# A change to a kernel

A Trainium2 kernel in Tile for eight cores. Each change is traced through the code before it is run; then its result is given, and at the end why.

## The inputs

From the reference program:

~~~python
D_MODEL = 1024
BATCH = 1
SEQ = 1024
DEPTH = 1
HEAD_DIM = 64
BLOCK_Q = 128
N_SB_HEADS = 4
DIL_PATTERNS = ((128, 1), (512, 4), (2048, 16))
N_DIL_GROUPS = len(DIL_PATTERNS)
N_DIL_HEADS = 4
N_FOX_HEADS = 4
N_DIFF_HEADS = 4
DIFF_QK_DIM = HEAD_DIM // 2
N_BRANCH = 4
BRANCH_WIDTH = 4 * HEAD_DIM
D_FF = 4 * D_MODEL
RMS_EPS = 1e-6
N_ALIBI = N_DIL_GROUPS * N_DIL_HEADS + N_DIFF_HEADS
SB_W = N_SB_HEADS * HEAD_DIM
DIL_W = N_DIL_GROUPS * N_DIL_HEADS * HEAD_DIM
FOX_W = N_FOX_HEADS * HEAD_DIM
DIFF_QK_W = N_DIFF_HEADS * 2 * DIFF_QK_DIM
DIFF_V_W = N_DIFF_HEADS * HEAD_DIM
GATE_W = N_BRANCH * D_MODEL
SPLIT_SIZES = (SB_W,) * 3 + (DIL_W,) * 3 + (FOX_W,) * 3 + (N_FOX_HEADS,) + (DIFF_QK_W, DIFF_QK_W, DIFF_V_W) + (GATE_W,)
D_IN = sum(SPLIT_SIZES)
SPLIT_OFFSETS = tuple(sum(SPLIT_SIZES[:i + 1]) for i in range(len(SPLIT_SIZES) - 1))
kernel_name = 'hybrid_gated_four_mixer_decoder'
_drawn_inputs = setup_float32
def setup_float32(seed: int = 0) -> dict:
    key = jax.random.key(0)
    ks = jax.random.split(key, 16)
    nrm = lambda k, shape, scale: jax.random.normal(k, shape, jnp.float32) * scale
    return {
        'x': nrm(ks[0], (BATCH, SEQ, D_MODEL), 1.0),
        'mix_norm_g': 1.0 + nrm(ks[1], (DEPTH, D_MODEL), 0.05),
        'w_in': nrm(ks[2], (DEPTH, D_MODEL, D_IN), D_MODEL ** -0.5),
        'b_forget': jax.random.uniform(ks[3], (DEPTH, N_FOX_HEADS), jnp.float32, 1.0, 4.0),
        'lambda_q1': nrm(ks[4], (DEPTH, DIFF_QK_DIM), 0.1),
        'lambda_k1': nrm(ks[5], (DEPTH, DIFF_QK_DIM), 0.1),
        'lambda_q2': nrm(ks[6], (DEPTH, DIFF_QK_DIM), 0.1),
        'lambda_k2': nrm(ks[7], (DEPTH, DIFF_QK_DIM), 0.1),
        'diff_norm_g': 1.0 + nrm(ks[8], (DEPTH, HEAD_DIM), 0.05),
        'w_branch': nrm(ks[9], (DEPTH, N_BRANCH, BRANCH_WIDTH, D_MODEL), BRANCH_WIDTH ** -0.5),
        'w_out': nrm(ks[10], (DEPTH, D_MODEL, D_MODEL), D_MODEL ** -0.5),
        'mlp_norm_g': 1.0 + nrm(ks[11], (DEPTH, D_MODEL), 0.05),
        'w_up': nrm(ks[12], (DEPTH, D_MODEL, D_FF), D_MODEL ** -0.5),
        'w_down': nrm(ks[13], (DEPTH, D_FF, D_MODEL), D_FF ** -0.5),
        'final_norm_g': 1.0 + nrm(ks[14], (D_MODEL,), 0.05),
    }
def setup_float32(seed=0):
    import zlib
    import numpy as np
    out = dict(_drawn_inputs(seed))
    spreads = {}
    factors = {'lambda_k1': 3.351, 'lambda_q2': 6.506, 'lambda_k2': 6.227, 'diff_norm_g': 2.957}
    for name, (base, spread) in spreads.items():
        noise = np.random.default_rng([zlib.crc32(name.encode()), seed]).standard_normal(out[name].shape)
        drawn = base * np.exp(spread * noise) if base else spread * noise
        out[name] = __import__('jax').numpy.asarray(drawn.astype(out[name].dtype))
    for name, factor in factors.items():
        out[name] = (out[name] * factor).astype(out[name].dtype)
    return out
def setup_inputs():
    return {k: jnp.asarray(v).astype(jnp.bfloat16) for k, v in setup_float32(0).items()}
~~~

## The kernel

This version passes the check below. Parts that the changes do not touch are left out, as marked.

~~~python
import numpy as np
import ml_dtypes
from concourse import mybir, bass
from concourse.replica_groups import get_dma_mask_from_physical, logical_to_physical_core_id
from concourse.libnrt import PhysicalAddress
AF = mybir.ActivationFunctionType
AL = mybir.AluOpType
AX = mybir.AxisListType
BF = mybir.dt.bfloat16
F32 = mybir.dt.float32
NEG = -1.0e30
KB = 1024
MASKS = ["Z0", "Z1", "Z2", "SC0", "Z3", "Z4", "Z5", "SC1", "TC0", "TC1", "ST0", "ST1", "SN0", "SN1",
         "D0S", "D0S_", "D0S__", "D0T", "D0T_", "D0T__", "D1Sp", "D1Sd", "D1Td", "D1Tp", "D2T", "D2S",
         "UGE", "UOX", "UXO", "MONE"]
MI = {n: i for i, n in enumerate(MASKS)}
def _bf(a):
    return np.asarray(a, dtype=np.float32).astype(ml_dtypes.bfloat16)
def _masks():
    out = np.zeros((2, 128, len(MASKS), 128), np.float32)
    a = np.arange(128)
    row, col = a[:, None], a[None, :]
    for r in range(2):
        def put(n, v):
            out[r, :, MI[n], :] = v
        def neg(ok):
            return np.where(ok, 0.0, NEG)
# ... lines 28 to 55 left out
def _pieces(v):
    v = np.asarray(v, np.float64)
    hi = v.astype(ml_dtypes.bfloat16).astype(np.float64)
    mid = (v - hi).astype(ml_dtypes.bfloat16).astype(np.float64)
    lo = (v - hi - mid).astype(ml_dtypes.bfloat16).astype(np.float64)
    return [hi, mid, lo]
# ... lines 62 to 85 left out
def _f32c():
    out = np.zeros((128, 132), np.float32)
    out[:, 0:128] = np.eye(128)
    out[0:4, 128:132] = np.triu(np.ones((4, 4)), 1)
    return out
def input_shard_spec():
    return {}
def kernel(tc, ins, outs):
    nc = tc.nc
    pe, act, dve, pool, sp = nc.tensor, nc.scalar, nc.vector, nc.gpsimd, nc.sync
    ET = mybir.EngineType
    GROUP = [list(range(8))]
# ... lines 98 to 105 left out
    DS = 32 ** -0.5
    with tc.sbuf_pool(name="cst", bufs=1) as cp, tc.sbuf_pool(name="main", bufs=1) as mp, \
            tc.psum_pool(name="ps", bufs=1) as pp:
        def bank(shape, dt=F32, name="T", tag="T"):
            return pp.tile(shape, dt, name=name, tag=tag, bufs={"T": 3, "O": 2, "gp": 1, "S": 2}[tag])
        def mt(shape, dt, name, off, bufs=1, tag=None):
            return mp.tile(shape, dt, name=name, tag=tag or name, bufs=bufs, offset=int(off * KB))
        xt = mt([128, 4, 1024], BF, "xt", 0)
        idt = cp.tile([128, 128], BF, name="idt")
        ident = idt[:]
        gT = cp.tile([128, 8], BF, name="gT")
        W = mt([128, 8, 14, 64], BF, "W", 16)
        WV = mt([128, 8, 257], BF, "WV", 30)
        WG = mt([128, 8, 768], BF, "WG", 42.25)
# ... lines 120 to 125 left out
        def xload(j):
            sp.dma_start(out=xt[:, j, :], in_=xv[bass.ds(pr, 1), j].rearrange("o i d -> (o i) d"))
        for j in range(2):
            xload(j)
        def wcol(dst, base):
            sp.dma_start(out=dst, in_=w_in[:, :, bass.ds(ph * 64 + base, 64)])
        for s, base in enumerate((512, 2304, 3584, 4356)):
            wcol(WV[:, :, s * 64:(s + 1) * 64], base)
# ... lines 134 to 139 left out
        QA = mt([128, 5, 512], BF, "QA", 74.25)
        SBQ = mt([64, 512], BF, "SBQ", 80.25)
        KA = mt([128, 8, 512], BF, "KA", 66.25)
        SBK = mt([64, 2, 512], BF, "SBK", 81.25)
        mk = cp.tile([128, len(MASKS), 128], BF, name="mk")
        def M(n, w=1):
            return mk[:, MI[n]:MI[n] + w, :].rearrange("p m c -> p (m c)")
# ... lines 147 to 156 left out
        bfg = cp.tile([128, 1], BF, name="bfg")
        sp.dma_start(out=bfg[:], in_=ins["b_forget"][0:1, bass.ds(ph, 1)].broadcast_to([128, 1]))
        fc = cp.tile([128, 132], F32, name="fc")
        sp.dma_start(out=fc[:], in_=c_f[:, :])
        identf, upper = fc[:, 0:128], fc[0:4, 128:132]
        ab = cp.tile([4, 2], F32, name="ab")
        sp.dma_start(out=ab[:], in_=c_ab[bass.ds(pr, 1)].rearrange("a o c -> (a o) c").broadcast_to([4, 2]))
        zero = cp.tile([128, 512], BF, name="zero")
        man = tc.manual_schedule(engines={ET.PE, ET.Activation, ET.DVE, ET.Pool, ET.SP})
        man.__enter__()
        pool.memset(zero[:], 0.0)
        def spin(n):
            for m in range(n):
                pe.matmul(bank([128, 512], name="spin", tag=("O", "gp")[m % 2])[:], lhsT=zero[:, 0:128], rhs=zero[:], start=True, stop=True)
        spin(14)
        mhalf = cp.tile([128, 8], F32, name="mhalf")
        pool.memset(mhalf[:], -0.5)
        warm = cp.tile([128, 1], F32, name="warm")
        act.activation(warm[:], mhalf[:, 0:1], AF.Square)
        Vt = mt([128, 8, 4, 66], BF, "Vt", 83.25)
        pool.memset(Vt[:], 1.0)
        V12 = mt([128, 2, 4, 66], BF, "V12", 87.5)
        pool.memset(V12[:], 1.0)
        pool.memset(mk[:, 0:3], 0.0)
        pool.memset(mk[:, 4:7], 0.0)
        hT = mt([128, 8, 512], BF, "hT", 34.25)
        gF = cp.tile([128, 8], F32, name="gF")
        dve.tensor_copy(gF[:], gT[:])
        ss = cp.tile([128, 4], F32, name="ss")
        rs = cp.tile([128, 4], F32, name="rs")
        fl = cp.tile([128, 8], F32, name="fl")
        def square(t):
            sq = mt([128, 1024], BF, "sq", 120.75, bufs=2)
            act.activation(sq[:], xt[:, t, :], AF.Square, accum_out=ss[:, t:t + 1])
        def stat(t):
            dve.tensor_scalar(ss[:, t:t + 1], ss[:, t:t + 1], 1.0 / 1024, 1e-6, AL.mult, AL.add)
            pool.tensor_tensor(rs[:, t:t + 1], ss[:, t:t + 1], mhalf[:, 0:1], AL.pow)
        def scale(t):
            dve.tensor_scalar(xt[:, t, :], xt[:, t, :], rs[:, t:t + 1], None, AL.mult)
            ta = bank([128, 5, 128], BF, name="ta")
            tb = bank([128, 3, 128], BF, name="tb", tag="S")
            for k in range(8):
                pe.transpose(ta[:, k, :] if k < 5 else tb[:, k - 5, :], xt[:, t, k * 128:(k + 1) * 128], ident)
            return ta, tb
        def evac(t, tp):
            c = slice(t * 128, (t + 1) * 128)
            dve.tensor_tensor(hT[:, 0:5, c], tp[0][:], gT[:, 0:5].unsqueeze(2).broadcast_to([128, 5, 128]), AL.mult)
            for k in range(5, 8):
                act.activation(hT[:, k, c], tp[1][:, k - 5, :], AF.Copy, scale=gF[:, k:k + 1])
        def vproj(t):
            pv = bank([128, 257], name="pv", tag="O")
            for k in range(8):
                pe.matmul(pv[:], lhsT=hT[:, k, t * 128:(t + 1) * 128], rhs=WV[:, k, :],
                          start=k == 0, stop=k == 7)
            act.activation(Vt[:, t, :, 0:64], pv[:, 0:256].rearrange("p (m c) -> p m c", c=64), AF.Copy)
            act.activation(fl[:, t:t + 1], pv[:, 256:257], AF.Copy)
        tps = {}
        def khalf(ps, t0):
            c = slice(t0 * 128, t0 * 128 + 256)
            for k in range(8):
                pe.matmul(ps[:, c], lhsT=W[:, k, 2:4, :].rearrange("p s c -> p (s c)"), rhs=hT[:, k, c],
                          start=k == 0 and t0 == 0, stop=k == 7, skip_group_check=True)
# ... lines 219 to 241 left out
        def proj(slots, tag="T"):
            ps = bank([128, 512], name="pj", tag=tag)
            for k in range(8):
                pe.matmul(ps[:], lhsT=W[:, k, 2 * slots:2 * slots + 2, :].rearrange("p s c -> p (s c)"), rhs=hT[:, k, :],
                          start=k == 0, stop=k == 7)
            return ps
        def perm(ap, c):
            return ap.rearrange("p (m c) -> p c m", c=c)
        SBKf = SBK[:].rearrange("p a c -> p (a c)")
        KF = KA[:].rearrange("p s c -> p (s c)")
        spt = mt([128, 8, 512], BF, "spt", 88.75)
        def zstep(S):
            j0 = S % 4
            w = 512 - 128 * j0
            z = bank([128, 512], name="z", tag="O")
            pe.matmul(z[:, 0:w], lhsT=SBKf[:, S * 128:(S + 1) * 128], rhs=SBQ[:, j0 * 128:512], start=True, stop=True)
            s = spt[:, S, 0:w]
            act.activation(s, z[:, 0:w], AF.Softplus)
            pool.tensor_tensor(s[:, 0:128], s[:, 0:128], M(f"ST{S // 4}"), AL.mult)
        ps = kps
        act.activation(SBK[:, 0, :], ps[0:64, :], AF.Copy)
        act.activation(KA[0:64, 0, :], ps[64:128, :], AF.Copy)
        ps = proj(3, "S")
# ... lines 265 to 269 left out
        with tc.collective(replica_groups=GROUP, shared_outs=[m[0] for m in moves], sems=1, stream="pair") as cc:
            for arm in tc.SwitchCoreId([ET.Pool], n=512):
                peer = logical_to_physical_core_id(arm.logical ^ 1, arm.node_id_4)
                pa = PhysicalAddress.from_phys(peer, node_id=arm.node_id_4)
                mask = get_dma_mask_from_physical(int(arm) % 128, peer)
                for dst, src in moves:
                    cc.remote_dma(dst, src, remote_sem=cc.sems[0], pid=pa.pnc, routing_id=pa.rid, dma_engine_mask=mask)
            cc.wait_inc(cc.sems[0], 16 * len(moves), acquire=[m[0] for m in moves])
        pool.memset(WG[0:1, 0, 0:1], 0.0)
        sp.dma_start(out=WG[:], in_=w_in[:, :, bass.ds(ph * 1024 + 4612, 768)])
        sp.dma_start(out=WG2[:], in_=w_in[:, :, bass.ds(ph * 1024 + 5380, 256)])
        lamv = cp.tile([128, 4, 32], BF, name="lamv")
        for n, nm_ in enumerate(("lambda_q1", "lambda_k1", "lambda_q2", "lambda_k2")):
            sp.dma_start(out=lamv[:, n, :], in_=ins[nm_][0:1, :].broadcast_to([128, 32]))
        dg = cp.tile([128, 64], BF, name="dg")
        sp.dma_start(out=dg[:], in_=ins["diff_norm_g"][0:1, :].broadcast_to([128, 64]))
        g2T = cp.tile([128, 8], BF, name="g2T")
        sp.dma_start(out=g2T[:], in_=ins["mlp_norm_g"][0].rearrange("(k p) -> p k", p=128))
        xl = cp.tile([128, 1024], BF, name="xl")
        sp.dma_start(out=xl[:], in_=ins["x"][0, bass.ds(pid * 128, 128), :])
        nm = cp.tile([128, 6, 4], BF, name="nm")
        nmp = cp.tile([128, 3, 2, 2], BF, name="nmp")
        junk = cp.tile([128, 512], BF, name="junk")
        tm = cp.tile([128, 12], F32, name="tm")
        MZ = M("Z0", 8).rearrange("p (o c) -> p o c", o=2)
        def masked_max(out, scores, mask, init=3.0e38):
            n = [int(v) for v in scores.shape[1:]]
            jk = junk[:, 0:int(np.prod(n))]
            if len(n) == 2:
                jk = jk.rearrange("p (a b) -> p a b", a=n[0])
            dve.tensor_tensor_reduce(jk, scores, mask, -1.0, init, AL.add, AL.min, out)
        def maxrow(slot, tag="T"):
            mr = bank([1, 512], name="mr", tag=tag)
            for j in range(4):
                pe.matmul(mr[0:1, j * 128:(j + 1) * 128], lhsT=nm[:, slot, j:j + 1], rhs=ident, start=True, stop=True)
            return mr
        def smax_diff():
            for j in range(4):
                w = (j + 1) * 128
                m = MZ[:, :, 512 - w:512]
                for part in range(1 if j < 2 else 2):
# ... lines 311 to 318 left out
                    for c in range(2):
# ... lines 320 to 324 left out
                        else:
                            masked_max(q_, tiles[c][:, 0:w], m[:, 1], t_)
                    yield
        def setmax_diff():
            mrs = [maxrow(1), maxrow(2)]
            act.activation(QA[32:33, 4, :], mrs[0][0:1, :], AF.Copy)
            dve.tensor_copy(QA[96:97, 4, :], mrs[1][0:1, :])
        ps = proj(0)
        act.activation(SBQ[:], ps[0:64, :], AF.Copy, scale=0.125)
        act.activation(QA[0:64, 0, :], ps[64:128, :], AF.Copy, scale=0.125)
        ps = proj(2)
# ... lines 336 to 340 left out
        ps = proj(4)
# ... lines 342 to 347 left out
        nbf = cp.tile([128, 1], F32, name="nbf")
        pool.tensor_scalar(nbf[:], bfg[:], -1.0, None, AL.mult)
        fsp = cp.tile([128, 8], F32, name="fsp")
        act.activation(fsp[:], fl[:], AF.Softplus, scale=-1.0, bias=nbf[:])
        ps = proj(5)
        dve.tensor_copy(KA[0:64, 4, :].rearrange("p (c m) -> p c m", c=2), perm(ps[0:64, :], 2))
        act.activation(KA[0:64, 5, :].rearrange("p (c m) -> p c m", c=8), perm(ps[64:128, :], 8), AF.Copy)
        next(sdiff)
        zstep(4)
        zstep(5)
        next(sdiff)
        ftp = bank([4, 2, 128], F32, name="ftp", tag="gp")
        for o in range(2):
            pe.matmul(ftp[:, o, :], lhsT=fsp[:, 4 * o:4 * o + 4], rhs=identf, start=True, stop=True)
        fo = cp.tile([4, 2, 128], F32, name="fo")
        fg = cp.tile([4, 128], F32, name="fg")
        fcum = cp.tile([4, 128], F32, name="fcum")
        fone = cp.tile([4, 128], F32, name="fone")
        pool.memset(fone[:], 1.0)
        dve.tensor_copy(fo[:], ftp[:])
        pool.tensor_tensor(fg[:], fo[:, 0, :], fo[:, 1, :], AL.add)
        dve.tensor_tensor_scan(fcum[:], fone[:], fg[:], 0.0, AL.mult, AL.add)
        ps = proj(6)
        VT = mt([128, 512], BF, "VT", 96.75)
        act.activation(VT[0:64, :].rearrange("p (c m) -> p c m", c=2), perm(ps[0:64, :], 2), AF.Copy)
        act.activation(VT[64:128, :].rearrange("p (c m) -> p c m", c=8), perm(ps[64:128, :], 8), AF.Copy)
        next(sdiff)
        zstep(6)
        zstep(7)
        warm = cp.tile([1, 1], F32, name="warm")
        act.activation(warm[:], fone[0:1, 0:1], AF.Exp)
        off2 = (None, 0, 384, 640)
        foff = cp.tile([4, 1], F32, name="foff")
        cn = cp.tile([4, 2, 128], F32, name="cn")
        pc = cp.tile([4, 3, 2, 128], BF, name="pc")
        def cumulate():
            fof = bank([4, 1], name="fof")
            pe.matmul(fof[:], lhsT=upper, rhs=fcum[:, 127:128], start=True, stop=True)
            dve.tensor_copy(foff[:], fof[:])
            dve.tensor_scalar(fcum[:], fcum[:], foff[:], None, AL.add)
            for o in range(2):
                dve.scalar_tensor_tensor(cn[:, o, :], fo[:, 1 - o, :], ab[:, o:o + 1], fcum[:], AL.mult, AL.add)
            yield
            for n in range(3):
                pool.tensor_copy(pc[:, n], cn[:])
                if n < 2:
                    pool.tensor_tensor(cn[:], cn[:], pc[:, n], AL.subtract)
                for o in range(2):
                    sp.dma_start(out=KA[65 + n:66 + n, 2 * o, :].rearrange("p (j c) -> p j c", c=128), in_=pc[:, n, o, :])
                yield
        wo = mt([128, 8, 1024], BF, "wo", 126.75)
        wov = ins["w_out"][0].rearrange("(k p) d -> p k d", p=128)
        sp.dma_start(out=wo[:, 0:4], in_=wov[:, 0:4])
        mrow = cp.tile([1, 512], F32, name="mrow")
        Y = mt([128, 4, 4, 64], BF, "Y", 118.75)
        rec = cp.tile([128, 4, 4], F32, name="rec")
        G = mt([128, 8, 6, 64], BF, "G", 102.75)
        def smax_dense(slot, ks):
            for j in range(4):
                w = (j + 1) * 128
                m = MZ[:, :, 512 - w:512]
                S = None
                for o in range(2):
                    if S is None or j >= 2:
                        S, c = bank([128, 512], name="S", tag="S"), 0
                    k0 = (ks + 2 * o) * 512
                    pe.matmul(S[:, c:c + w], lhsT=QA[0:71, slot, j * 128:(j + 1) * 128], rhs=KF[0:71, k0:k0 + w],
                              start=c == 0, stop=o == 1 or j >= 2, skip_group_check=True)
                    c += w
                    if j < 2:
                        if o == 1:
                            masked_max(nm[:, slot, j:j + 1], S[:, 0:c].rearrange("p (o c) -> p o c", o=2), m)
                    elif o == 0:
                        masked_max(tm[:, 8 + j:9 + j], S[:, 0:w], m[:, 0])
                    else:
                        masked_max(nm[:, slot, j:j + 1], S[:, 0:w], m[:, 1], tm[:, 8 + j:9 + j])
                    if j >= 2 or o == 1:
                        yield
        def setmax(slot):
            mr = maxrow(slot)
            act.activation(QA[64:65, slot, :], mr[0:1, :], AF.Copy)
        def smax_dil():
            for j in range(4):
                S = bank([128, 512], name="S", tag="S")
                f0 = 0 if j else 64
                view = S[:, 0:384].rearrange("p (o c) -> p o c", o=2)[:, :, f0:192]
                keys = KA[0:71, 1:4:2, :][:, :, max(0, 128 * j - 64):128 * j + 128]
                mask = M("D0S", 3).rearrange("p (o c) -> p o c", o=2)[:, :, f0:192]
                pe.matmul(view, lhsT=QA[0:71, 1, j * 128:(j + 1) * 128], rhs=keys, start=True, stop=False,
                          skip_group_check=True)
                pe.matmul(S[:, 384:512], lhsT=QA[0:71, 3, j * 128:(j + 1) * 128],
                          rhs=KA[0:71, 5, j * 128:(j + 1) * 128], start=False, stop=True, skip_group_check=True)
                masked_max(nm[:, 3, j:j + 1], view, mask)
                masked_max(nm[:, 5, j:j + 1], S[:, 384:512], M("D2S"))
                yield
                c, b = j // 2, j % 2
                w = (b + 1) * 128
                S = bank([128, 512], name="S", tag="S")
                pe.matmul(S[:, 0:w], lhsT=QA[0:71, 2, j * 128:(j + 1) * 128],
                          rhs=KA[0:71, 4, c * 256:c * 256 + w], start=True, stop=True)
                masked_max(nm[:, 4, j:j + 1], S[:, 0:w], M("D1Sp", 2)[:, 256 - w:256])
                yield
        def setmax_dil():
            m0, m1, m2 = maxrow(3), maxrow(4, "S"), maxrow(5, "S")
            act.activation(mrow[:], m0[0:1, :], AF.Copy)
            dve.tensor_tensor(mrow[:].rearrange("o (m c) -> o m c", c=2), mrow[:].rearrange("o (m c) -> o m c", c=2),
                              m1[0:1, :].rearrange("o (c m) -> o m c", c=2), AL.min)
            dve.tensor_tensor(mrow[:].rearrange("o (m c) -> o m c", c=8), mrow[:].rearrange("o (m c) -> o m c", c=8),
                              m2[0:1, :].rearrange("o (c m) -> o m c", c=8), AL.min)
            dve.tensor_copy(QA[64:65, 1, :], mrow[:])
            act.activation(QA[64:65, 2, :].rearrange("o (c m) -> o c m", c=2), perm(mrow[:], 2), AF.Copy)
            dve.tensor_copy(QA[64:65, 3, :].rearrange("o (c m) -> o c m", c=8), perm(mrow[:], 8))
        def newP():
            return mt([128, 512], BF, "PT", 96.75, bufs=6)
        def pv_dense(O, P, S, mix, n):
            j0 = S % 4
            for j in range(j0, 4):
                pe.matmul(O[:, j, 0:n], lhsT=P[:, (j - j0) * 128:(j - j0 + 1) * 128], rhs=Vt[:, S, mix, 0:n],
                          start=S == 0 and j == j0, stop=False, skip_group_check=True)
        pend = []
        def drain(n):
            while len(pend) > n:
                pend.pop(0)()
        def pipelined(order, score, value, done=None, lag=3):
            for S in order:
                P = score(S)
                pend.append(lambda S=S, P=P: value(S, P))
                if S == order[-1] and done is not None:
                    pend.append(done)
                drain(lag)
                yield
        def attn_dense(slot, ks, mix, O, done):
            def score(S):
                j0 = S % 4
                w = 512 - 128 * j0
                T = bank([128, 512])
                pe.matmul(T[:, 0:w], lhsT=KA[0:71, ks + 2 * (S // 4), j0 * 128:(j0 + 1) * 128],
                          rhs=QA[0:71, slot, j0 * 128:512], start=True, stop=False)
                pe.matmul(T[:, 0:128], lhsT=ident, rhs=M(f"TC{S // 4}"), start=False, stop=True)
                P = newP()
                act.activation(P[:, 0:w], T[:, 0:w], AF.Exp)
                return P
            return pipelined(range(8), score, lambda S, P: pv_dense(O(), P, S, mix, 65), done)
        def attn_diff(Os, done):
            def score(S):
                j0 = S % 4
                w = 512 - 128 * j0
                Ts = [bank([128, 512]) for c in range(2)]
                for c in range(2):
                    rows = slice(64 * c, 64 * c + 36)
                    pe.matmul(Ts[c][:, 0:w], lhsT=KA[rows, 6 + S // 4, j0 * 128:(j0 + 1) * 128],
                              rhs=QA[rows, 4, j0 * 128:512], start=True, stop=False)
                Ps = []
                for c in range(2):
                    pe.matmul(Ts[c][:, 0:128], lhsT=ident, rhs=M(f"TC{S // 4}"), start=False, stop=True)
                    P = newP()
                    act.activation(P[:, 0:w], Ts[c][:, 0:w], AF.Exp)
                    Ps.append(P)
                return Ps
            def value(S, Ps):
                for c in range(2):
                    pv_dense(Os[c](), Ps[c], S, 3, 65)
            return pipelined(range(8), score, value, done, 2)
        def attn_sb(O, done):
            def score(S):
                j0 = S % 4
                w = 512 - 128 * j0
                T = bank([128, 512])
                pe.matmul(T[:, 0:w], lhsT=SBKf[:, S * 128:(S + 1) * 128], rhs=SBQ[:, j0 * 128:512], start=True, stop=False)
                pe.matmul(T[:, 0:128], lhsT=ident, rhs=M(f"SN{S // 4}"), start=False, stop=False)
                o = S // 4
                for o2 in range(2):
                    tri = "UGE" if o2 == o else "UXO" if o == 0 else "UOX"
                    pe.matmul(T[:, 0:w], lhsT=M(tri), rhs=spt[:, 4 * o2 + j0, 0:w], start=False, stop=j0 == 3 and o2 == 1)
                if j0 < 3:
                    pe.matmul(T[:, 128:w], lhsT=M("MONE"), rhs=sp2[:, off2[j0 + 1]:off2[j0 + 1] + w - 128],
                              start=False, stop=True)
                P = newP()
                act.activation(P[:, 0:w], T[:, 0:w], AF.Exp)
                return P
            return pipelined((0, 4, 1, 5, 2, 6, 3, 7), score, lambda S, P: pv_dense(O(), P, S, 0, 64), done)
        def attn_dil(OD, done):
            def score0(S):
                j0, o = S % 4, S // 4
                w = 192 if j0 < 3 else 128
                T = bank([128, 512], tag="ST"[S % 2])
                pe.matmul(T[:, 0:w], lhsT=KA[0:71, 1 + 2 * o, j0 * 128:(j0 + 1) * 128],
                          rhs=QA[0:71, 1, j0 * 128:j0 * 128 + w], start=True, stop=True)
                dve.tensor_tensor(T[:, 0:w], T[:, 0:w], M("D0T", 3)[:, o * 192:o * 192 + w], AL.add)
                P = newP()
                act.activation(P[:, 0:w], T[:, 0:w], AF.Exp)
                return P
            def score1(b):
                w = 256 if b % 2 == 0 else 128
                T = bank([128, 512], tag="ST"[b % 2])
                pe.matmul(T[:, 0:w], lhsT=KA[0:71, 4, b * 128:(b + 1) * 128], rhs=QA[0:71, 2, b * 128:b * 128 + w],
                          start=True, stop=False, skip_group_check=True)
                pe.matmul(T[:, 256:384], lhsT=KA[0:71, 5, b * 128:(b + 1) * 128], rhs=QA[0:71, 3, b * 128:(b + 1) * 128],
                          start=False, stop=True, skip_group_check=True)
                P = newP()
                dst, src, cap = P[:, 0:384], T[:, 0:384], M("D1Td", 3)
                if w == 128:
                    dst, src = (v[:, 0:512].rearrange("p (a c) -> p a c", a=2)[:, :, 0:128] for v in (P, T))
                    cap = mk[:, MI["D1Td"]:MI["D1Td"] + 3:2, :]
                dve.tensor_tensor(src, src, cap, AL.add)
                act.activation(dst, src, AF.Exp)
                return P
            def value(s, P):
                D = OD()
                if s < 8:
                    j0 = s % 4
                    w = 192 if j0 < 3 else 128
                    pe.matmul(D[0:65, j0 * 128:j0 * 128 + w], lhsT=Vt[:, s, 1, 0:65], rhs=P[:, 0:w],
                              start=s == 0, stop=False, skip_group_check=True)
                    return
                b = s - 8
                c, mb = b // 2, b % 2
                w = 256 if mb == 0 else 128
                od1 = D[0:65, :].rearrange("v (m c) -> v c m", c=2)
                od2 = D[0:65, :].rearrange("v (m c) -> v c m", c=8)
                pe.matmul(od1[:, c, mb * 128:mb * 128 + w], lhsT=V12[:, 0, b, 0:65], rhs=P[:, 0:w],
                          start=False, stop=False, skip_group_check=True)
                pe.matmul(od2[:, 2 * b:2 * b + 2, :], lhsT=V12[:, 1, b, 0:65], rhs=P[:, 256:384],
                          start=False, stop=b == 3, skip_group_check=True)
            return pipelined(range(12), lambda s: score0(s) if s < 8 else score1(s - 8), value, done)
        def gates():
            for d in range(6):
                gp = bank([128, 512], name="gate", tag="O" if d in (1, 5) else "gp")
                for k in range(8):
                    pe.matmul(gp[:], lhsT=WG[:, k, d * 128:(d + 1) * 128], rhs=hT[:, k, :], start=k == 0, stop=k == 7)
                    if k == 7:
                        act.activation(G[:, :, d, :], gp[:].rearrange("p (s i) -> p s i", s=8), AF.Tanh, scale=0.5)
                    if k % 2 == 1:
                        yield
        gate = gates()
        class Lazy:
            def __init__(self, shape, name, tag="O"):
                self.a, self.t = (shape, name, tag), None
            def __call__(self):
                if self.t is None:
                    self.t = bank(self.a[0], name=self.a[1], tag=self.a[2])
                return self.t
        def fill(n):
            for _ in range(n):
                next(gate, None)
        def run(main, sides, fills):
            for n, _ in enumerate(main):
                for side in sides:
                    next(side, None)
                fill(int(fills[n]))
            for side in sides:
                for _ in side:
                    pass
        def bc(ap):
            return ap.unsqueeze(2).broadcast_to([128, 4, 64])
        def smax_then_set(slot, ks):
            yield
            yield from smax_dense(slot, ks)
            setmax(slot)
            yield
        cum = cumulate()
        fill(1)
        next(cum)
        next(sdiff)
        next(cum)
        fill(1)
        next(sdiff)
        fill(3)
        for _ in cum:
            pass
        sp2 = mt([128, 768], BF, "sp2", 108.75)
        for j in range(1, 4):
            w = 512 - 128 * j
            pool.tensor_tensor(sp2[:, off2[j]:off2[j] + w], spt[:, j, 0:w], spt[:, 4 + j, 0:w], AL.add)
        for j in (2, 1):
            nxt = sp2[:, off2[j + 1]:off2[j + 1] + 384 - 128 * j]
            dst = sp2[:, off2[j] + 128:off2[j] + 512 - 128 * j]
            pool.tensor_tensor(dst, dst, nxt, AL.add)
        sp.dma_start(out=wo[:, 4:8], in_=wov[:, 4:8])
        wbr = mt([128, 2, 4, 1024], BF, "wbr", 142.75)
        wbv = ins["w_branch"][0].rearrange("(t u) (h c) d -> u c t h d", t=2, h=4)
        for u in range(2):
            for t in range(2):
                sp.dma_start(out=wbr[u * 64:(u + 1) * 64, t], in_=wbv[u, :, t])
        g3 = cp.tile([128, 1024], BF, name="g3")
        sp.dma_start(out=g3[:], in_=ins["final_norm_g"].rearrange("(o d) -> o d", o=1).broadcast_to([128, 1024]))
        wupv = ins["w_up"][0].rearrange("(k p) (f c) -> f p k c", p=128, c=512)
        wdnv = ins["w_down"][0].rearrange("(f q p) d -> f p q d", p=128, q=4)
        wup, wdn = [None] * 8, [None] * 8
        for f, off in ((5, 158.75), (6, 166.75), (0, 0), (1, 8), (2, 16), (3, 24), (4, 58.25)):
            wup[f] = mt([128, 8, 512], BF, f"wup{f}", off)
            sp.dma_start(out=wup[f][:], in_=wupv[f])
        vtp = bank([128, 4, 128], BF, name="vtp")
        for b in range(4):
            pe.transpose(vtp[:, b, :], VT[:, b * 128:(b + 1) * 128], ident)
        fill(3)
        setmax_diff()
        act.activation(V12[:, 0, :, 0:64], vtp[:, :, 0:64], AF.Copy)
        act.activation(V12[:, 1, :, 0:64], vtp[:, :, 64:128], AF.Copy)
        fill(2)
        lp = cp.tile([128, 2, 32], F32, name="lp")
        pool.tensor_tensor(lp[:], lamv[:, 0:4:2, :], lamv[:, 1:4:2, :], AL.mult)
        ls = cp.tile([128, 2], F32, name="ls")
        dve.tensor_reduce(ls[:], lp[:], AX.X, AL.add)
        le = cp.tile([128, 2], F32, name="le")
        act.activation(le[:], ls[:], AF.Exp)
        nlam = cp.tile([128, 1], F32, name="nlam")
        pool.tensor_tensor(nlam[:], le[:, 1:2], le[:, 0:1], AL.subtract)
        pool.tensor_scalar(nlam[:], nlam[:], -0.2, None, AL.add)
        dg8 = cp.tile([128, 64], F32, name="dg8")
        pool.tensor_scalar(dg8[:], dg[:], 0.8, None, AL.mult)
        df = cp.tile([128, 4, 64], F32, name="df")
        df2 = cp.tile([128, 4, 64], F32, name="df2")
        dss = cp.tile([128, 4], F32, name="dss")
        O1 = Lazy([128, 4, 66], "O1")
        O2 = Lazy([128, 4, 66], "O2")
        OF = Lazy([128, 4, 66], "OF")
        OD = Lazy([66, 512], "OD", "gp")
        OS = Lazy([128, 4, 66], "OS")
        def done1():
            dve.reciprocal(rec[:, 0, :], O1()[:, :, 64])
            dve.tensor_tensor(df[:], O1()[:, :, 0:64], bc(rec[:, 0, :]), AL.mult)
        def done2():
            dve.reciprocal(rec[:, 1, :], O2()[:, :, 64])
            dve.tensor_scalar(rec[:, 1, :], rec[:, 1, :], nlam[:], None, AL.mult)
            dve.tensor_tensor(df2[:], O2()[:, :, 0:64], bc(rec[:, 1, :]), AL.mult)
        def diff_tail():
            dve.tensor_tensor(df[:], df[:], df2[:], AL.add)
            yield
            pool.tensor_tensor(df2[:], df[:], df[:], AL.mult)
            yield
            dve.tensor_reduce(dss[:], df2[:], AX.X, AL.add)
            dve.tensor_scalar(dss[:], dss[:], 1.0 / 64, 1e-6, AL.mult, AL.add)
            pool.tensor_tensor(dss[:], dss[:], mhalf[:, 0:4], AL.pow)
            yield
            dve.tensor_tensor(df[:], df[:], bc(dss[:]), AL.mult)
            yield
            dve.tensor_tensor(Y[:, :, 3, :], df[:], dg8[:].unsqueeze(1).broadcast_to([128, 4, 64]), AL.mult)
        def donef():
            dve.reciprocal(rec[:, 3, :], OF()[:, :, 64])
            dve.tensor_tensor(Y[:, :, 2, :], OF()[:, :, 0:64], bc(rec[:, 3, :]), AL.mult)
        odS = mt([65, 512], F32, "odS", 120.75)
        def doned():
            dve.tensor_copy(odS[:], OD()[0:65, :])
        def done12():
            done1()
            done2()
        run(attn_diff([O1, O2], done12), [smax_then_set(0, 0)], "11111111")
        run(attn_dense(0, 0, 2, OF, donef), [smax_dil()], "11111100")
        fill(24)
        GR = mt([128, 8, 6, 64], BF, "GR", 110.75)
        with tc.collective(replica_groups=GROUP, shared_outs=[GR[:]], sems=1, stream="gate") as cc:
            inc = cc.remote_dma_broadcast_einops(GR[:], G[:], remote_sem=cc.sems[0], rearrange="R p S d i -> S p R d i")
            cc.wait_inc(cc.sems[0], inc, acquire=[GR[:]])
        G2 = mt([128, 8, 2, 64], BF, "G2", 42.25)
        GR2 = mt([128, 8, 2, 64], BF, "GR2", 116.75)
        def last_gates():
            for d in range(2):
                gp = bank([128, 512], name="gate", tag=("O", "T")[d])
                for k in range(8):
                    pe.matmul(gp[:], lhsT=WG2[:, k, d * 128:(d + 1) * 128], rhs=hT[:, k, :], start=k == 0, stop=k == 7)
                    if k == 7:
                        act.activation(G2[:, :, d, :], gp[:].rearrange("p (s i) -> p s i", s=8), AF.Tanh, scale=0.5)
                    if k % 2 == 1:
                        yield
        last = last_gates()
        yp = {}
        ysT = mt([128, 8, 2, 64], BF, "ysT", 122.75)
        def ytrans(t):
            yp[t] = bank([128, 512], BF, name="yp", tag="S")
            for j in range(4):
                pe.transpose(yp[t][:, j * 128:(j + 1) * 128], Y[:, j, 2 * t:2 * t + 2, :].rearrange("p u c -> p (u c)"), ident)
            dve.tensor_copy(ysT[:, :, t, :], yp[t][:].rearrange("p (s i) -> p s i", s=8))
        sb, dil, dtail = attn_sb(OS, None), attn_dil(OD, doned), diff_tail()
        next(sb)
        setmax_dil()
        for c in "sgddgsddgsddgsddsdddds":
            next({"s": sb, "d": dil, "g": last}[c])
            if c == "s":
                next(dtail, None)
        next(sb)
        drain(2)
        ytrans(1)
        next(last)
        ot = bank([128, 4, 66], name="ot", tag="gp")
        for j in range(4):
            pe.transpose(ot[:, j, 0:65], odS[:, j * 128:(j + 1) * 128], identf[0:65, 0:65])
        dve.reciprocal(rec[:, 2, :], ot[:, :, 64])
        dve.tensor_tensor(Y[:, :, 1, :], ot[:, :, 0:64], bc(rec[:, 2, :]), AL.mult)
        drain(0)
        act.activation(Y[:, :, 0, :], OS()[:, :, 0:64], AF.Copy)
        next(last)
        ytrans(0)
        yr = mt([128, 2, 8, 64], BF, "yr", 124.75)
        with tc.collective(replica_groups=GROUP, shared_outs=[yr[:]], sems=1) as cc:
            inc = cc.remote_dma_broadcast_einops(yr[:], ysT[:], remote_sem=cc.sems[0], rearrange="R p S t i -> S p t R i")
            cc.wait_inc(cc.sems[0], inc, acquire=[yr[:]])
        for _ in last:
            pass
        spin(2)
        with tc.collective(replica_groups=GROUP, shared_outs=[GR2[:]], sems=1, stream="gate") as cc:
            inc = cc.remote_dma_broadcast_einops(GR2[:], G2[:], remote_sem=cc.sems[0], rearrange="R p S d i -> S p R d i")
            cc.wait_inc(cc.sems[0], inc, acquire=[GR2[:]])
        wup[7] = mt([128, 8, 512], BF, "wup7", 34.25)
        for f, off in ((0, 42.25), (1, 88.75), (2, 50.25), (3, 66.25), (4, 74.25), (5, 142.75), (6, 150.75), (7, 126.75)):
            wdn[f] = mt([128, 4, 1024], BF, f"wdn{f}", off)
            sp.dma_start(out=wdn[f][:], in_=wdnv[f])
            if f == 0:
                sp.dma_start(out=wup[7][:], in_=wupv[7])
        mT = [bank([128, 4, 128], name="mT", tag="S") for _ in range(2)]
        mS = mt([128, 8, 128], BF, "mS", 122.75)
        def branch(t, d0, nd, outs_):
            for d in range(nd):
                for h in range(4):
                    for u in range(2):
                        c = (d0 + d) * 128
                        o, first = outs_[u]
                        pe.matmul(o[:, :, d, :], lhsT=wbr[u * 64:(u + 1) * 64, t, h, c:c + 128],
                                  rhs=yr[u * 64:(u + 1) * 64, t, 2 * h:2 * h + 2, :],
                                  start=first and h == 0 and d == 0, stop=h == 3, skip_group_check=True)
        def gating(gate_, o, nd):
            gb = mt([128, 2, nd * 64], BF, f"gb{nd}", 96.75 if nd == 4 else 100.75, bufs=4)
            dve.scalar_tensor_tensor(gb[:], gate_.rearrange("p r d i -> p r (d i)"), 1.0,
                                     o.rearrange("p r d i -> p r (d i)"), AL.add, AL.mult)
            return gb
        def fold(n, d0, nd, gb, first):
            half, dd = d0 // 4, d0 % 4
            for r in range(2):
                pe.matmul(mT[half][:, dd:dd + nd, r:128:2], lhsT=ident, rhs=gb[:, r],
                          start=first and r == 0, stop=n == 3, skip_group_check=True)
            if n == 3:
                for e in range(0, nd, 2):
                    act.activation(mS[:, d0 + e:d0 + e + 2, :], mT[half][:, dd + e:dd + e + 2, :], AF.Copy, scale=0.5)
        bA = [bank([128, 2, 4, 64], name="bp", tag="O" if n == 3 else "T") for n in range(4)]
        bB = [bank([128, 2, 2, 2, 64], name="bq", tag=("gp", "O")[u]) for u in range(2)]
        branch(0, 0, 4, [(bA[0], True), (bA[1], True)])
        gA = [gating(GR[:, 2 * n:2 * n + 2, 0:4, :], bA[n][:], 4) for n in range(2)]
        branch(1, 0, 4, [(bA[2], True), (bA[3], True)])
        gA += [gating(GR[:, 2 * n:2 * n + 2, 0:4, :], bA[n][:], 4) for n in range(2, 4)]
        for t in range(2):
            branch(t, 4, 2, [(bB[u][:, t], t == 0) for u in range(2)])
        bC = [bank([128, 2, 2, 2, 64], name="bq", tag="T") for u in range(2)]
        for t in range(2):
            branch(t, 6, 2, [(bC[u][:, t], t == 0) for u in range(2)])
        gB = [gating(GR[:, 2 * n:2 * n + 2, 4:6, :], bB[n % 2][:, n // 2], 2) for n in range(4)]
        for n in range(4):
            fold(n, 0, 4, gA[n], n == 0)
        for n in range(4):
            fold(n, 4, 2, gB[n], n == 0)
        gC = [gating(GR2[:, 2 * n:2 * n + 2, :, :], bC[n % 2][:, n // 2], 2) for n in range(4)]
        xo = [bank([128, 512], name="xo", tag=tg) for tg in ("T", "O")]
        def wout(half, ks):
            for k in ks:
                pe.matmul(xo[half][:], lhsT=mS[:, k, :], rhs=wo[:, k, half * 512:(half + 1) * 512],
                          start=k == 0, stop=k == 7)
        x1b = mt([128, 1024], BF, "x1b", 118.75)
        x1 = mt([128, 1024], F32, "x1", 110.75)
        h2T = mt([128, 8, 128], BF, "h2T", 120.75)
        st = cp.tile([128, 8], F32, name="st")
        scr = mt([128, 1024], BF, "scr", 100.75)
        def resid(half):
            c = slice(half * 512, half * 512 + 512)
            dve.tensor_tensor(x1b[:, c], xo[half][:], xl[:, c], AL.add)
        hps = {}
        def flip(half):
            hps[half] = hp = bank([128, 4, 128], BF, name="hp", tag=("gp", "S")[half])
            for k in range(4):
                pe.transpose(hp[:, k, :], x1b[:, (half * 4 + k) * 128:(half * 4 + k + 1) * 128], ident)
        def h2(half):
            k4 = slice(half * 4, half * 4 + 4)
            dve.tensor_tensor(h2T[:, k4, :], hps[half][:], g2T[:, k4].unsqueeze(2).broadcast_to([128, 4, 128]), AL.mult)
        ups = {}
        def up(f, ks):
            if f not in ups:
                ups[f] = bank([128, 4, 128], name="ups")
            for q in range(4):
                for k in ks:
                    pe.matmul(ups[f][:, q, :], lhsT=wup[f][:, k, q * 128:(q + 1) * 128], rhs=h2T[:, k, :],
                              start=k == 0 and q == 0, stop=k == 7 and q == 3, skip_group_check=True)
# ... lines 827 to 841 left out
        for half in range(2):
            c = slice(half * 512, half * 512 + 512)
            dve.tensor_tensor(x1[:, c], xo[half][:], xl[:, c], AL.add)
            act.activation(scr[:, c], x1[:, c], AF.Square, accum_out=st[:, half:half + 1])
        dve.tensor_tensor(st[:, 2:3], st[:, 0:1], st[:, 1:2], AL.add)
        dve.tensor_scalar(st[:, 2:3], st[:, 2:3], 1.0 / 1024, 1e-6, AL.mult, AL.add)
        dve.reciprocal(st[:, 3:4], st[:, 2:3])
        aT = mt([128, 8, 4, 128], BF, "aT", 102.75)
# ... lines 850 to 856 left out
        of = mt([128, 1024], BF, "of", 118.75, tag="x1b")
        og = mt([128, 8, 1024], BF, "og", 0)
        rso = cp.tile([128, 1], F32, name="rso")
        rsg = cp.tile([128, 8], F32, name="rsg")
        def down(n):
            c = chunks[n]
            for f in range(8):
                for q in range(4):
                    pe.matmul(dn[n][:], lhsT=aT[:, f, q, :], rhs=wdn[f][:, q, c],
                              start=f == 0 and q == 0, stop=f == 7 and q == 3)
            dve.scalar_tensor_tensor(x1[:, c], dn[n][:], st[:, 3:4], x1[:, c], AL.mult, AL.add)
            if n < 3:
                act.activation(scr[:, c], x1[:, c], AF.Square, accum_out=st[:, 4 + n:5 + n])
            else:
                dve.tensor_tensor_reduce(scr[:, c], x1[:, c], x1[:, c], 1.0 / 1024, st[:, 1:2], AL.mult, AL.add, st[:, 2:3])
            dve.tensor_tensor(of[:, c], x1[:, c], g3[:, c], AL.mult)
        with tc.collective(replica_groups=GROUP, shared_outs=[og[:], rsg[:]], sems=5) as cc:
            def arms():
                for arm in tc.SwitchCoreId([ET.Pool], n=512):
                    rank = arm.logical % 8
                    root = logical_to_physical_core_id(arm.logical - rank, arm.node_id_4)
                    pa = PhysicalAddress.from_phys(root, node_id=arm.node_id_4)
                    yield arm, rank, root, dict(pid=pa.pnc, routing_id=pa.rid,
                                                dma_engine_mask=get_dma_mask_from_physical(int(arm) % 128, root))
            for n in range(3):
                down(n)
            for arm, rank, root, to in arms():
                for n in range(3):
                    cc.remote_dma(og[:, rank, chunks[n]], of[:, chunks[n]], remote_sem=cc.sems[n], **to)
            dve.tensor_reduce(st[:, 0:1], st[:, 4:7], AX.X, AL.add)
            dve.tensor_scalar(st[:, 1:2], st[:, 0:1], 1.0 / 1024, 1e-6, AL.mult, AL.add)
            down(3)
            pool.tensor_tensor(rso[:], st[:, 2:3], mhalf[:, 0:1], AL.pow)
            for arm, rank, root, to in arms():
                cc.remote_dma(og[:, rank, chunks[3]], of[:, chunks[3]], remote_sem=cc.sems[3], **to)
# ... lines 892 to 908 left out
~~~

## The check

Each version is built for the chip and then run in the instruction-level simulator with its race detector on. The run must end, and the outputs must be finite and agree with the reference within bounds. A version can fail by a data race, a semaphore race, a deadlock, NaN or inf, wrong values, a read of memory that it has not written, or a refusal by the build. The simulator fills memory that was never written with NaN and refuses most reads of bytes that still belong to an earlier tile. Tile gives a tile its slot at its first write; tiles of one tag take their slots in the order in which the code first writes them, while other ready work may be reordered; a deadlock over slots is found when the kernel is built.

## Change 1, to the kernel above

~~~diff
--- before.py
+++ after.py
@@ -447,6 +447,8 @@
                           rhs=KA[0:71, 4, c * 256:c * 256 + w], start=True, stop=True)
                 masked_max(nm[:, 4, j:j + 1], S[:, 0:w], M("D1Sp", 2)[:, 256 - w:256])
                 yield
+            setmax_dil()
+            yield
         def setmax_dil():
             m0, m1, m2 = maxrow(3), maxrow(4, "S"), maxrow(5, "S")
             act.activation(mrow[:], m0[0:1, :], AF.Copy)
@@ -615,14 +617,6 @@
         fill(3)
         for _ in cum:
             pass
-        sp2 = mt([128, 768], BF, "sp2", 108.75)
-        for j in range(1, 4):
-            w = 512 - 128 * j
-            pool.tensor_tensor(sp2[:, off2[j]:off2[j] + w], spt[:, j, 0:w], spt[:, 4 + j, 0:w], AL.add)
-        for j in (2, 1):
-            nxt = sp2[:, off2[j + 1]:off2[j + 1] + 384 - 128 * j]
-            dst = sp2[:, off2[j] + 128:off2[j] + 512 - 128 * j]
-            pool.tensor_tensor(dst, dst, nxt, AL.add)
         sp.dma_start(out=wo[:, 4:8], in_=wov[:, 4:8])
         wbr = mt([128, 2, 4, 1024], BF, "wbr", 142.75)
         wbv = ins["w_branch"][0].rearrange("(t u) (h c) d -> u c t h d", t=2, h=4)
@@ -656,6 +650,14 @@
         pool.tensor_scalar(nlam[:], nlam[:], -0.2, None, AL.add)
         dg8 = cp.tile([128, 64], F32, name="dg8")
         pool.tensor_scalar(dg8[:], dg[:], 0.8, None, AL.mult)
+        sp2 = mt([128, 768], BF, "sp2", 108.75)
+        for j in range(1, 4):
+            w = 512 - 128 * j
+            pool.tensor_tensor(sp2[:, off2[j]:off2[j] + w], spt[:, j, 0:w], spt[:, 4 + j, 0:w], AL.add)
+        for j in (2, 1):
+            nxt = sp2[:, off2[j + 1]:off2[j + 1] + 384 - 128 * j]
+            dst = sp2[:, off2[j] + 128:off2[j] + 512 - 128 * j]
+            pool.tensor_tensor(dst, dst, nxt, AL.add)
         df = cp.tile([128, 4, 64], F32, name="df")
         df2 = cp.tile([128, 4, 64], F32, name="df2")
         dss = cp.tile([128, 4], F32, name="dss")
@@ -693,7 +695,8 @@
             done1()
             done2()
         run(attn_diff([O1, O2], done12), [smax_then_set(0, 0)], "11111111")
-        run(attn_dense(0, 0, 2, OF, donef), [smax_dil()], "11111100")
+        sdil = smax_dil()
+        run(attn_dense(0, 0, 2, OF, donef), [sdil, sdil], "11111100")
         fill(24)
         GR = mt([128, 8, 6, 64], BF, "GR", 110.75)
         with tc.collective(replica_groups=GROUP, shared_outs=[GR[:]], sems=1, stream="gate") as cc:
@@ -720,8 +723,7 @@
             dve.tensor_copy(ysT[:, :, t, :], yp[t][:].rearrange("p (s i) -> p s i", s=8))
         sb, dil, dtail = attn_sb(OS, None), attn_dil(OD, doned), diff_tail()
         next(sb)
-        setmax_dil()
-        for c in "sgddgsddgsddgsddsdddds":
+        for c in "sddgsddgsddgsdddgsddds":
             next({"s": sb, "d": dil, "g": last}[c])
             if c == "s":
                 next(dtail, None)
~~~

### Trace

1. The hunks in order.
 - `smax_dil` gains `setmax_dil()` and one more `yield` at its end. Touched: PSUM tags T (one tile) and S (two), `nm` slots 3 to 5, `mrow`, row 64 of `QA` slots 1 to 3.
 - The `sp2` block leaves its place before the `wo[:, 4:8]` load.
 - The block reappears unchanged after `dg8`: SBUF 108.75 KiB, Pool adds from `spt`.
 - `sdil` is created once and passed twice as a side of `run`.
 - The direct `setmax_dil()` goes, and the order string becomes `"sddgsddgsddgsdddgsddds"`. Touched: tags T, S, O, gp and the list `pend`.

2. Name binding. `setmax_dil` is defined below `smax_dil`, but the generator body runs only inside the later `run`, when both names exist.

3. `run` with `[sdil, sdil]`. The main generator yields 8 times and each trip calls `next(side, None)` twice on one object. Trip 0 does both halves of j=0; trips 1 and 2 do j=1 and j=2; trip 3 finishes j=3 with yield 8. Trip 4 calls `setmax_dil()` first, then the second `next` ends the generator and returns None. Later trips and the final `for _ in side` do nothing. So `setmax_dil` is emitted exactly once.

4. Are the maxima complete at trip 4? `masked_max` has written columns 0 to 3 of `nm` slots 3, 4 and 5 by yield 8. `maxrow(3)`, `maxrow(4, "S")` and `maxrow(5, "S")` read those only. The writes to `QA[64:65, 1..3]` come after the last `smax_dil` matmul reading `QA[0:71, 1..3]`, and the interleaved `attn_dense(0, ...)` reads slot 0. Tile tracks the write-after-read, so neither a premature maximum nor a stomped query row appears.

5. Could the extra tiles inside attention close a slot cycle? At trip 4, `m0` needs one of three T slots; each earlier T tile has its `AF.Exp` already emitted by `score`. `m1` and `m2` need both S slots; the last two S tiles, for j=3, are read by already emitted `masked_max` calls. The new readers, `act.activation(mrow[:], m0...)` and the two DVE mins, are emitted before any next T or S tile. ACT waits for the DVE mins before its `QA` slot 2 copy, while DVE waits only for the earlier ACT copy and PE. Every wait points backward in program order.

6. O and gp during this run. The fills are unchanged: ten steps before `attn_diff`, 18 after it, so gate d=5 opens at trip 2. There `pend` has just popped `done12`, freeing O1 and O2; OF opens at trip 3. Two O slots suffice.

7. `sp2`. Its 1,536 bytes end at 110.25 KiB; `G` ends at 108.75 and `GR` starts at 110.75. Its sources lie in `spt`, which was written by all eight `zstep` calls, and `wdn1` overlays `spt` only much later. The first reader is `attn_sb`, after the new place. On Pool it now follows the `nlam` chain, which waits on `le` from ACT, itself fed by `lp`, emitted earlier. No loop forms there.

8. The new string. Letters: s 6, d 12, g 4, equal to the old counts. With the two outside `next(sb)` calls `sb` yields 8 times; `dil` yields 12. Neither raises StopIteration.

9. `pend` at the start. After `attn_dense` it holds v6, v7, donef. The outside `next(sb)` pops v6, `s` pops v7, first `d` pops `donef`, second `d` pops sb0, which opens OS. The first `g` then opens the gate tile, also O. Before, that gate opened ahead of OS. Does the swap overfill O? OF's last read, in `donef`, and gate 5's Tanh are both already emitted, so two slots are available. `d2` pops d0 and opens OD in gp, after gate 4's Tanh.

10. `pend` at the end. After d11 it holds d10, d11, doned; the last `s` leaves d11, doned, sb6; the outside `next(sb)` leaves doned, sb6, sb7. `drain(2)` emits `doned`, so `odS` is written before the `ot` transposes and OD is released before `ot` takes gp. `dtail` still gets six steps, so `Y[:, :, 3, :]` precedes `ytrans(1)`.

11. PT and the T gate. At most four P tiles wait with lag 3, against six slots. All four `g` steps finish d=0; d=1 opens T at the later `next(last)`, after the last score.

12. Weighing. The omitted parts of `_masks`, `_augs` and `smax_diff` are not altered. The riskiest new access is the three `maxrow` tiles amid dense attention; it closes on the emitted `masked_max` and `AF.Exp` readers. The OS and gate swap closes on `donef` being popped first. The forecast is that the version passes.

Verdict before the run: it passes the check (chance of passing: 92 in 100).

### Result

The version passed the check.

## Why change 1 passed

A near version deadlocked:

~~~text
concourse.bass_interp.DeadlockException: Deadlock detected!
Tile wdn0_4256 (needed by I-4257, InstDMACopy from kernel.py::756) is waiting for a slot of tag 'wdn0' (without tag= or offset=, a tile's tag is its name) of pool 'main' (bufs=1); live tiles on the bytes of that tag's free slots: G2_4021.
Tile ot_4218 (needed by I-4219, InstMatmult from kernel.py::736) is waiting for a slot of tag 'gp' of pool 'ps' (bufs=1); all of that tag's slots are held by OD_4082.
If the tiles on a line above must be live at the same time, raise bufs= for their tag or give some of them another tag.
[cut]
~~~

From that version to this one:

~~~diff
--- before.py
+++ after.py
@@ -724,5 +724,5 @@
         sb, dil, dtail = attn_sb(OS, None), attn_dil(OD, doned), diff_tail()
         next(sb)
-        for c in "sddgsddgsddgsddgsddsdd":
+        for c in "sddgsddgsddgsdddgsddds":
             next({"s": sb, "d": dil, "g": last}[c])
             if c == "s":
~~~

The tightest place is the end of the order string. `ot` takes tag `gp` (one slot), which `OD` holds until `doned` has read it, so `doned` must be emitted before the `ot` transposes.

In the passing string the closing letters are `ddds`. After d11 and `doned` are pushed, `drain(3)` leaves d10, d11, doned. The last `s` leaves d11, doned, sb6, the outside `next(sb)` leaves doned, sb6, sb7, and `drain(2)` pops `doned`.

The near string ends in `sdd`. Its last letter leaves d10, d11, doned; `next(sb)` leaves d11, doned, sb7; `drain(2)` pops only d11. `doned` then waits for `drain(0)`, which stands after the transposes. The message names exactly this pair: `ot_4218` needs `gp`, held by `OD_4082`. The `wdn0` line (bytes of `G2`) is likely downstream, since `G2`'s d=1 Tanh and its send come after the blocked transposes.

The rule comes from the code, `"gp": 1` and the position of `drain(2)`, and from the message. Both strings hold six s, twelve d and four g; only their order differs. The original string also ends in `dddds`, which protected it in the same way. The build-time deadlock yields no program.

On a chip. No chip run of this version is shown, and a pass in the simulator leaves that open.

The trace in hindsight. The forecast was right. Step 10 decided it: it follows `pend` through the last letters to "doned, sb6, sb7" and has `drain(2)` emit `doned` before `ot` takes gp, the very order that the near version lost. Its counts hold on a recount, as do the eight yields of step 3, the gate step of step 6 and the pops of step 9. Step 12 ranked the `maxrow` tiles as riskiest, while the near run broke at the place step 10 closed. Step 7's "all eight `zstep` calls" rests partly on left-out lines: only `zstep(4)` to `zstep(7)` are printed. The pass settles the slot doubts of steps 5, 6 and 9 for the build and simulator.

To carry over. When an interleaving string feeds a lagged pending list, replay the list through the last letters and the following `drain(n)`, and check that the last reader of a one-slot PSUM tag is emitted before the next tile of that tag; equal letter counts do not show it.
